# A change to a kernel

A Trainium2 kernel in raw Bass. Each change is traced through the code before it is run; then its result is given, and at the end why.

## The inputs

From the reference program:

~~~python
D_MODEL = 1024
BATCH = 1
SEQ = 256
DEPTH = 1
CTX_LEN = 256
GRID_W = 64
D_CONV = 1024
CONV_W = 3
N_Q_HEADS = 8
N_KV_HEADS = 2
HEAD_DIM = 128
GROUP = N_Q_HEADS // N_KV_HEADS
ROPE_THETA = 10000.0
D_FF = 2816
Q_BLOCK = 128
EPS = 1e-6
N_MOD = 9
Q_W = N_Q_HEADS * HEAD_DIM
KV_W = N_KV_HEADS * HEAD_DIM
PIECE_WIDTHS = (D_CONV, D_CONV, D_CONV, Q_W, KV_W, KV_W, 2 * D_MODEL)
D_IN = int(sum(PIECE_WIDTHS))
SPLITS = tuple(int(s) for s in np.cumsum(PIECE_WIDTHS)[:-1])
DEPTH_2 = 2
CHUNK = 64
A_HEADS = 4
A_WIDTH = D_MODEL
A_HEAD_DIM = A_WIDTH // A_HEADS
CONV_WIDTH = 4
B_HEADS = 8
B_WIDTH = D_MODEL
B_HEAD_DIM = B_WIDTH // B_HEADS
SB_BLOCK = 128
POOL_WINDOWS = (2, 4, 8, 16)
C_GROUPS = len(POOL_WINDOWS)
C_WIDTH = 2 * D_MODEL
C_GROUP_DIM = C_WIDTH // C_GROUPS
N_EVEN = (DEPTH_2 + 1) // 2
N_ODD = DEPTH_2 // 2
EVEN_SPLITS = [A_WIDTH] * 5 + [A_HEADS] * 2 + [B_WIDTH] * 4
EVEN_IN = sum(EVEN_SPLITS)
EVEN_OUT = A_WIDTH + B_WIDTH
ODD_IN = 2 * C_WIDTH
def setup_inputs(seed=0):
    out = dict(first_inputs(seed))
    for name, value in second_inputs(seed + 1).items():
        if name != "x":
            out[name + "_2"] = value
    return out
def setup_inputs(seed=0):
    import zlib
    import numpy as np
    out = dict(_drawn_inputs(seed))
    spreads = {}
    factors = {'q_norm_g': 8.0,
     'k_norm_g': 8.0,
     'post_norm_g_2': 2.909,
     'bias_i_2': 64.0,
     'head_norm_g_2': 4.2}
    for name, (base, spread) in spreads.items():
        noise = np.random.default_rng([zlib.crc32(name.encode()), seed]).standard_normal(out[name].shape)
        drawn = base * np.exp(spread * noise) if base else spread * noise
        out[name] = __import__('jax').numpy.asarray(drawn.astype(out[name].dtype))
    for name, factor in factors.items():
        out[name] = (out[name] * factor).astype(out[name].dtype)
    return out
~~~

## The kernel

This version passes the check below. Parts that the changes do not touch are left out, as marked.

~~~python
from contextlib import ExitStack
import numpy as np
import concourse.bass as bass
from concourse import mybir
F32 = mybir.dt.float32
F32R = mybir.dt.float32r
ALU = mybir.AluOpType
ACT = mybir.ActivationFunctionType
AX = mybir.AxisListType.X
D = 1024
T = 256
DFF = 2816
EPS = 1e-6
NEG = -1e30
WR = 6
SR = 4
LOOK = 3
NS = 6
LANES = 3
LAG = 2
VEC = {}
_at = 0
for _name, _n in (("n1", 8), ("n2", 8), ("n3", 8), ("fin", 8), ("pre0", 8), ("pre1", 8), ("post0", 8),
                  ("post1", 8), ("hn", 8), ("conv", 24), ("bmod", 72), ("cqk", 64), ("psc", 16),
                  ("qg", 1), ("kg", 1), ("c", 16), ("bi", 1), ("bf", 1)):
    VEC[_name] = (_at, _at + _n)
    _at += _n
NVEC = _at
CON = {}
_at = 0
for _name, _n in (("id", 128), ("one", 128), ("perm", 128), ("tri", 128), ("m01", 128), ("nst", 128),
                  ("nca", 128), ("sel", 512), ("cos", 256), ("sin", 256), ("cnt", 26), ("eps", 1),
                  ("hot", 16)):
    CON[_name] = (_at, _at + _n)
    _at += _n
NCON = _at
def constants():
    c = np.zeros((128, NCON), np.float32)
    def put(name, a):
        c[:, CON[name][0]:CON[name][0] + a.shape[1]] = a
# ... lines 41 to 64 left out
    put("cnt", np.tile(np.array(cnt, np.float32)[None, :], (128, 1)))
# ... lines 66 to 71 left out
class Queue:
    def __init__(self, sem):
        self.sem, self.n, self.ops, self.seen = sem, 0, [], {}
    def wait(self, toks):
        for s, v in toks:
            if self.seen.get(id(s), 0) < v:
                self.seen[id(s)] = v
                self.ops.append(lambda e, s=s, v=v: e.wait_ge(s, v))
    def __call__(self, fn, *toks, mark=True):
        self.wait(toks)
        if not mark:
            self.ops.append(fn)
            return None
        self.n += 1
        self.ops.append(lambda e, s=self.sem: fn(e).then_inc(s, 1))
        return (self.sem, self.n)
    def now(self):
        return (self.sem, self.n)
    def play(self, e):
        for op in self.ops:
            op(e)
class Ring:
    def __init__(self, aps, free=()):
        self.aps, self.n, self.free = aps, 0, [list(free) for _ in aps]
    def take(self):
        n = len(self.aps)
        i = next((self.n + j) % n for j in range(n) if self.free[(self.n + j) % n] is not None)
        self.n = i + 1
        free = self.free[i]
        self.free[i] = None
        return i, self.aps[i], free
    def give(self, i, *toks):
        self.free[i] = list(toks)
class Act:
    def __init__(self, h, l):
        self.h, self.l, self.tok = h, l, [[] for _ in range(h.shape[1])]
        self.ctx = [[] for _ in range(h.shape[1])]
def build_program(nc, w, out):
    with ExitStack() as ctx:
        def sem(name):
            return ctx.enter_context(nc.semaphore(name))
        def sbuf(st, name, shape, dt=F32):
            return st.enter_context(nc.sbuf_tensor(name, shape, dt))
# ... lines 115 to 119 left out
        V = sbuf(ctx, "V", [128, NVEC])
        C = sbuf(ctx, "C", [128, NCON])
        X = sbuf(ctx, "X", [128, 8, 512])
        W = sbuf(ctx, "W", [128, WR, 4, 256])
        WH = sbuf(ctx, "WH", [128, SR, 4, 256], F32R)
        WL = sbuf(ctx, "WL", [128, SR, 4, 256], F32R)
        XH = sbuf(ctx, "XH", [128, 8, 512], F32R)
        XL = sbuf(ctx, "XL", [128, 8, 512], F32R)
        TS = sbuf(ctx, "TS", [128, NS, 512])
        SQ = sbuf(ctx, "SQ", [128, 3, 512])
        RS = sbuf(ctx, "RS", [128, 2, 512])
        MOD = sbuf(ctx, "MOD", [128, 72, 2])
        AM = sbuf(ctx, "AM", [128, 3, 2, 8])
        GM = sbuf(ctx, "GM", [128, 2, 2, 8])
        SC = sbuf(ctx, "SC", [128, 16])
        AC0 = sbuf(ctx, "AC0", [128, 4, 256])
        P = ctx.enter_context(nc.psum_tensor("P", [128, 8, 512], F32))
        def vec(name, i=0, n=1):
            return V[:, VEC[name][0] + i:VEC[name][0] + i + n]
        def con(name, a=0, b=None, rows=128):
            s, e = CON[name]
            return C[0:rows, s + a:(e if b is None else s + b)]
        fg = Ring([P[:, i, :] for i in range(4)])
        bg = Ring([P[:, i, :] for i in range(4, 7)])
        ts = Ring([TS[:, i, :] for i in range(NS)])
        sq = Ring([SQ[:, i, :] for i in range(3)])
        rs = Ring([RS[:, i, :] for i in range(2)])
        NB = P[:, 7, :]
        nb_free = [[]]
        def load(i, dst, src, q=act):
            q(lambda e: e.dma_start(dst, src).then_inc(s_in[i], 16), mark=False)
            return (s_in[i], 16)
        t_v = load(0, V[:, :], w["vecs"])
        t_c = load(1, C[:, :], w["consts"])
        t_x, t_cx = (s_in[2], 16), (s_in[3], 16)
        def load_x():
            load(2, X[:, :, 256:512], w["xt"].rearrange("(k p) t -> p k t", p=128), sp)
            load(3, X[:, :, 0:256], w["ctxt"].rearrange("(k p) t -> p k t", p=128), sp)
        class Stream:
            def __init__(self):
                self.specs = []
                self.loaded = self.split = self.used = self.nsplit = 0
                self.wfree = {}
                self.hl = Ring([i for i in range(SR)])
                self.tok = {}
                self.slot = {}
            def pump(self):
                while self.loaded < len(self.specs) and (
                        self.loaded < WR or (self.loaded - WR) in self.wfree):
                    i = self.loaded
                    s = i % WR
                    src, nk, raw = self.specs[i]
                    n = src.shape[2]
                    sp.wait(self.wfree.get(i - WR, []))
                    sp(lambda e, s=s, src=src, nk=nk, n=n: e.dma_start(W[:, s, 0:nk, 0:n], src)
                       .then_inc(s_w[s], 16), mark=False)
                    self.tok[i] = (s_w[s], 16 * (i // WR + 1))
                    if i == WR - 1:
                        load_x()
                    self.loaded += 1
            def prep(self):
                self.pump()
                while (self.split < self.loaded and self.split < self.used + LOOK + 1):
                    i = self.split
                    src, nk, raw = self.specs[i]
                    if raw:
                        self.split += 1
                        continue
                    if all(f is None for f in self.hl.free):
                        break
                    s, _, free = self.hl.take()
                    a = W[:, i % WR, 0:nk, :]
                    h, l = WH[:, s, 0:nk, :], WL[:, s, 0:nk, :]
                    th = act(lambda e, h=h, a=a: e.activation(h, a, ACT.Copy), self.tok[i], *free)
                    tl = dve(lambda e, l=l, a=a, h=h: e.tensor_tensor(l, a, h.bitcast(F32), ALU.subtract),
                             self.tok[i], th, *free)
                    self.wfree[i] = [th, tl]
                    self.slot[i] = (s, h, l, [th, tl])
                    self.split += 1
                    self.pump()
            def take(self):
                self.prep()
                i = self.used
                self.used += 1
                assert i < self.split, "a chunk that isn't ready"
                if self.specs[i][2]:
                    return i, W[:, i % WR, 0:self.specs[i][1], :], None, [self.tok[i]]
                s, h, l, toks = self.slot[i]
                return i, h, l, toks
            def done(self, i, tok):
                if self.specs[i][2]:
                    self.wfree[i] = [tok]
                else:
                    self.hl.give(self.slot[i][0], tok)
                self.prep()
        st = Stream()
        prog = []
        back = []
        turn_at = [0]
        late = []
        def flush():
            while late:
                late.pop(0)()
# ... lines 223 to 233 left out
        def drain():
            while back:
                tick()
        def chunks_of(wt, r0, nk, c0, n=256, raw=False):
            out_ = []
            k = 0
# ... lines 240 to 244 left out
            return out_
        def gemm(wt, r0, nk, c0, xa, cols, evict, transposed=True, x0=0):
            specs = chunks_of(wt, r0, nk, c0)
            a, b = cols
            def run():
                flush()
                x = xa()
                ng = 2 if transposed else (b - a) // 128
                slots = [fg.take() for _ in range(ng)]
                k0 = 0
                for src, m, _ in specs:
                    i, h, l, toks = st.take()
                    pe.wait(toks)
                    for j in range(ng):
                        _, ps, free = slots[j]
                        pe.wait(free)
                        for k in range(m):
                            kk = k0 + k
                            pe.wait(x.tok[x0 + kk])
                            if a == 0:
                                pe.wait(x.ctx[x0 + kk])
                            last = kk == nk - 1
                            if transposed:
                                o = ps[:, 0:b - a]
                                trip = [(h[:, k, j * 128:j * 128 + 128], x.h[:, x0 + kk, a:b]),
                                        (h[:, k, j * 128:j * 128 + 128], x.l[:, x0 + kk, a:b]),
                                        (l[:, k, j * 128:j * 128 + 128], x.h[:, x0 + kk, a:b])]
                            else:
                                o = ps[:, 0:256]
                                ta = a + j * 128
                                trip = [(x.h[:, x0 + kk, ta:ta + 128], h[:, k, :]),
                                        (x.h[:, x0 + kk, ta:ta + 128], l[:, k, :]),
                                        (x.l[:, x0 + kk, ta:ta + 128], h[:, k, :])]
                            for n, (s_, m_) in enumerate(trip):
                                fin = last and n == 2
                                t = pe(lambda e, f=(kk == 0 and n == 0), g=fin, o=o, s_=s_, m_=m_:
                                       e.matmul(o, s_, m_, start=f, stop=g),
                                       mark=fin or (n == 2 and k == m - 1 and j == ng - 1))
                        if last:
                            tok = t
                            give = evict(j, o, tok)
                            fg.give(slots[j][0], *give)
                    st.done(i, pe.now())
                    k0 += m
                    tick()
            prog.append((specs, run))
            more(2 if nk > 8 else 1)
        def call(fn):
            prog.append(([], fn))
        def split(src, x, k, cols, toks, then, scale=None):
            h, l = x.h[:, k, cols[0]:cols[1]], x.l[:, k, cols[0]:cols[1]]
            x.tok[k] = None
            th = act(lambda e: e.activation(h, src, ACT.Copy, scale=1.0 if scale is None else scale), *toks)
            def low():
                if scale is None:
                    tl = dve(lambda e: e.tensor_tensor(l, src, h.bitcast(F32), ALU.subtract), th)
                else:
                    tl = dve(lambda e: e.scalar_tensor_tensor(l, src, scale, h.bitcast(F32), ALU.mult,
                                                              ALU.subtract), th)
                x.tok[k] = [th, tl]
                then([th, tl])
            late.append(low)
        class Stats:
            def __init__(self, n, cols):
                self.n, self.i, self.cols = n, 0, cols
                self.o = NB[:, 0:cols]
                self.late = []
            def add(self, srcs, toks):
                s, q, free = sq.take()
                c = 0
                for src, scale in srcs:
                    d = q[:, c:c + src.shape[1]]
                    c += src.shape[1]
                    t = act(lambda e, d=d, src=src, scale=scale: e.activation(d, src, ACT.Square, scale=scale), *toks, *free)
                self.late.append((s, q[:, 0:self.cols], t))
                if len(self.late) > LAG:
                    self.sum()
            def sum(self):
                s, q, t = self.late.pop(0)
                f, g = self.i == 0, self.i == self.n - 1
                if f:
                    pe.wait(nb_free[0])
                self.t = pe(lambda e, o=self.o: e.matmul(o, con("one"), q, start=f, stop=g), t, t_c)
                sq.give(s, self.t)
                self.i += 1
            def finish(self):
                while self.late:
                    self.sum()
            def rstd(self, dim, src=None, t=None):
                own = src is None
                if own:
                    src, t = self.o, self.t
# ... lines 337 to 343 left out
                return s, r, t3, t2
        def normed(xap, xtok, r, rtok, scale, shift, k, cols, to, *free):
            h, l = XH[:, k, cols[0]:cols[1]], XL[:, k, cols[0]:cols[1]]
            s, tmp, tf = ts.take()
            tmp = tmp[:, 0:xap.shape[1]]
            t1 = dve(lambda e, tmp=tmp: e.scalar_tensor_tensor(tmp, xap, scale, r, ALU.mult, ALU.mult), rtok, *xtok, *tf)
            if shift is None:
                th = act(lambda e, tmp=tmp: e.activation(h, tmp, ACT.Copy), t1, *free)
            else:
                th = act(lambda e, tmp=tmp: e.activation(h, tmp, ACT.Identity, bias=shift), t1, *free)
            def low():
                if shift is None:
                    tl = dve(lambda e: e.tensor_tensor(l, tmp, h.bitcast(F32), ALU.subtract), th, *free)
                else:
                    tl = dve(lambda e: e.scalar_tensor_tensor(l, tmp, shift, h.bitcast(F32), ALU.add,
                                                              ALU.subtract), th, *free)
                to[k] += [th, tl]
                ts.give(s, th, tl)
            late.append(low)
        def trail(n):
            while len(late) > n:
                late.pop(0)()
        tsc = act(lambda e: e.activation(SC[:, :], vec("c", 0, 16), ACT.Silu), t_v)
        mod_tok = {}
        acc_free = [[], []]
        mod_todo = []
        def mod_src(g, k):
            src = w["w_mod"][k * 128:k * 128 + 128, g * 1024:g * 1024 + 1024]
            return [(src.rearrange("p (t c) -> p t c", c=256), 4, True)]
        def mods_first(g):
            specs = [x for k in range(8) for x in mod_src(g, k)]
            def run():
                two = [bg.take() for _ in range(2)]
                pe.wait([tsc, t_c] + two[0][2] + two[1][2])
                for k in range(8):
                    i, a, _, toks = st.take()
                    pe.wait(toks)
                    for n in range(2):
                        t = pe(lambda e, a=a, k=k, n=n: e.matmul(two[n][1][0:2, :], SC[:, 2 * k:2 * k + 2],
                                                                 a[:, 2 * n:2 * n + 2, :], start=k == 0, stop=k == 7),
                               mark=n == 1)
                    st.done(i, t)
                rows = [ts.take() for _ in range(2)]
                tc = []
                for n in range(2):
                    tc.append(dve(lambda e, n=n: e.tensor_copy(rows[n][1][0:2, :], two[n][1][0:2, :]), t, *rows[n][2]))
                ps = two[0][1]
                for j in range(8):
                    t = pe(lambda e, j=j: e.matmul(ps[:, 2 * j:2 * j + 2],
                                              rows[j // 4][1][0:2, (j % 4) * 128:(j % 4) * 128 + 128],
                                              con("id", 0, 2, 2), start=True, stop=True), *tc)
                for n in range(2):
                    ts.give(rows[n][0], t)
                mod_out(g, ps, (0, 1), t)
                for n in range(2):
                    bg.give(two[n][0], mod_tok[g])
            prog.append((specs, run))
        def mod_out(g, ps, vs, t):
            for v in vs:
                t = dve(lambda e, v=v: e.tensor_tensor(
                    MOD[:, 8 * g:8 * g + 8, v], ps[:, v:v + 15:2], vec("bmod", 8 * g, 8), ALU.add), t, t_v)
            mod_tok[g] = t
        def mod_part(g, k, vs):
            specs = mod_src(g, k)
            def run():
                if k == 0:
                    while mod_todo:
                        tick()
                i, a, _, toks = st.take()
                for v in vs:
                    acc = ACC[v]()
                    c = SC[:, 2 * k + v:2 * k + v + 1]
                    if k == 0:
                        t = dve(lambda e, acc=acc, c=c: e.tensor_scalar(acc, a, c, None, ALU.mult), *toks, tsc, *acc_free[v])
                    else:
                        t = dve(lambda e, acc=acc, c=c: e.scalar_tensor_tensor(acc, a, c, acc, ALU.mult, ALU.add), *toks,
                                acc_free[v])
                    acc_free[v] = t if k < 7 else [t]
                st.done(i, t)
                if k == 7:
                    mod_todo.append(g)
                    back.insert(0, mod_sum(g, vs))
# ... lines 426 to 441 left out
        def mod_list(gs):
            for g in gs:
                for k in range(8):
                    mod_plan.append((g, k, (0, 1) if g < 5 else (0,)))
        def more(n):
            for _ in range(n):
                if mod_plan:
                    mod_part(*mod_plan.pop(0))
        def need(*gs):
            for g in gs:
                while g not in mod_tok:
                    tick()
        def mod(i, k, v):
            return MOD[:, 8 * i + k, v:v + 1]
        def scales(n, name, i):
            for v in range(2 if n < 2 else 1):
                t = dve(lambda e, v=v: e.scalar_tensor_tensor(
                    AM[:, n, v, :], MOD[:, 8 * i:8 * i + 8, v], 1.0, vec(name, 0, 8), ALU.add, ALU.mult),
                    mod_tok[i])
            am_tok[n] = t
        am_tok = {}
        gm_tok = {}
        def gates(n, i):
            for v in range(2 - n):
                t = dve(lambda e, v=v: e.tensor_scalar(
                    GM[:, n, v, :], MOD[:, 8 * i:8 * i + 8, v], 0.5, None, ALU.mult), mod_tok[i])
            gm_tok[n] = t
        hx = Act(XH, XL)
        xs = {}
        x_tok = [[t_x, t_cx] for _ in range(8)]
        pe_mark = {"hx": []}
        def norm_mod(n, i, both):
            def run():
                a = 0 if both else 256
                stt = xs.pop("st", None)
                if stt is None:
                    stt = Stats(8, 512 - a)
                    for k in range(8):
                        stt.add([(X[:, k, a:512], 1.0)], x_tok[k])
                stt.finish()
                free = pe_mark["hx"]
                s, r, f = rs.take()
                t = act(lambda e: e.activation(r[:, a:512], NB[:, 0:512 - a], ACT.Sqrt, scale=1.0 / D,
                                               bias=con("eps")), stt.t, t_c, *f)
                nb_free[0] = [t]
                halves = ((0, (256, 512), hx.tok), (1, (0, 256), hx.ctx))[:2 if both else 1]
                rt = [dve(lambda e, c=c: e.reciprocal(r[:, c[0]:c[1]], r[:, c[0]:c[1]]), t)
                      for _, c, _ in (halves if n == 0 else halves[:1])]
                for k in range(8):
                    hx.tok[k], hx.ctx[k] = [], []
                def one(k, v, c, to, tr):
                    normed(X[:, k, c[0]:c[1]], x_tok[k], r[:, c[0]:c[1]], tr, AM[:, n, v, k:k + 1],
                           mod(i, k, v), k, c, to, am_tok[n], mod_tok[i], *free)
                    trail(2)
                if n == 0:
                    for k in range(8):
                        for (v, c, to), tr in zip(halves, rt):
                            one(k, v, c, to, tr)
                else:
                    for v, c, to in halves:
                        if v == 1:
                            rt = [dve(lambda e, c=c: e.reciprocal(r[:, c[0]:c[1]], r[:, c[0]:c[1]]), t)]
                        for k in range(8):
                            one(k, v, c, to, rt[0])
                flush()
                rs.give(s, *hx.tok[7], *hx.ctx[7])
            return run
        def ffn(win, wout, n, both, hid, square):
# ... lines 510 to 541 left out
            for f0, f1 in ((0, 12), (12, 22)):
                def mark():
                    hid_free[0] = [pe.now()]
                call(mark)
# ... lines 546 to 552 left out
            def end():
                pe_mark["hx"] = [pe.now()]
            call(end)
        def square_of(a):
            def square(k):
                if k == 0:
                    xs["st"] = Stats(8, 512 - a)
                xs["st"].add([(X[:, k, a:512], 1.0)], x_tok[k])
            return square
        def square_twice(k):
            if k == 0:
                xs["st"] = Stats(8, 512)
            xs["st"].add([(X[:, k, 256:512], 1.0), (X[:, k, 256:512], vec("fin", k))], x_tok[k])
        ACC = [lambda: AC0[:, :, :], lambda: ph["acc"][:, :, :]]
        now = lambda: [q.now() for q in (pe, act, dve) if q.n]
        mods_first(0)
        call(lambda: [square_of(0)(k) for k in range(8)])
        mods_first(1)
        call(lambda: scales(0, "n1", 1))
        call(norm_mod(0, 0, True))
        ph = {}
        def open_ffn(tag, n):
            def run():
                s = ExitStack()
                ph["st"] = s
                h = sbuf(s, f"GH{tag}", [128, 12, n], F32R)
                l = sbuf(s, f"GL{tag}", [128, 12, n], F32R)
                ph["hid"] = Act(h, l)
                if n == 512:
                    ph["acc"] = sbuf(s, "AC1", [128, 4, 256])
            return run
        def close():
            ph["st"].close()
        call(open_ffn(1, 512))
        mod_list([2, 3, 4, 5])
# ... lines 588 to 613 left out
        def ev_copy(dst, key, base=0):
            def evict(j, ps, tok):
                t = act(lambda e: e.activation(m[dst][:, base + j, 0:ps.shape[1]], ps, ACT.Copy), tok, *m["f"])
                m[key][base + j] = t
                return [t]
            return evict
        WIN = w["w_in"]
# ... lines 621 to 715 left out
            def missing(i):
                h = i // 2
                return not (("q", h) in m["ready"] and ("k", h // 4, 0) in m["ready"]
                            and ("k", h // 4, T) in m["ready"])
# ... lines 720 to 744 left out
        def start_attention():
            back.append(attention())
# ... lines 747 to 819 left out
        def open_ga():
            gk["f"] = now()
# ... lines 822 to 834 left out
        def reuse():
            m["f"] = [pe.now()]
            m["o2"] = Act(m["y"].h, m["y"].l)
# ... lines 838 to 840 left out
        def marks():
            pe_mark["hx"] = [pe.now()]
# ... lines 843 to 886 left out
        def norm_plain(gain):
            def run():
                stt = xs.pop("st")
                stt.finish()
                s, r, t, _ = stt.rstd(D)
                for k in range(8):
                    hx.tok[k] = []
                    normed(X[:, k, 256:512], x_tok[k], r, t, vec(gain, k), None, k, (256, 512), hx.tok,
                           *pe_mark["hx"])
                    trail(2)
                flush()
                rs.give(s, *hx.tok[7])
# ... lines 899 to 901 left out
        WAB = w["w_in_ab_2"]
        def open_even():
# ... lines 904 to 920 left out
            e["br"] = Ring([X[:, 2 * i:2 * i + 2, 0:256] for i in range(4)], f)
            t = dve(lambda en: en.memset(e["cv"][:, :, :], 0.0), *f)
            e["cr"] = Ring([e["cv"][:, i, :] for i in range(3)], [t])
            e["gz"] = dve(lambda en: en.memset(e["g"][:, :, :], 0.0), *f)
        call(open_even)
        def gate_rows():
            specs = []
            for c in range(2):
                src = WAB[c * 512:c * 512 + 512, 5120:5248].rearrange("(t p) c -> p t c", p=128)
                specs.append((src, 4, True))
            def run():
                fi, ps, free = bg.take()
                fi2, ps2, free2 = bg.take()
                pe.wait(free + free2)
                for c in range(2):
                    i, a, _, toks = st.take()
                    pe.wait(toks)
                    for k in range(4):
                        kk = 4 * c + k
                        pe.wait(hx.tok[kk])
                        for hf, src in ((0, XH), (1, XL)):
                            f, g = kk == 0 and hf == 0, kk == 7 and hf == 1
                            xx = src[:, kk, 256:512].bitcast(F32)
                            pe(lambda en, xx=xx, a=a, f=f, g=g, k=k: en.matmul(
                                ps[0:4, 0:T], a[:, k, 0:4], xx, start=f, stop=g), mark=False)
                            t = pe(lambda en, xx=xx, a=a, f=f, g=g, k=k: en.matmul(
                                ps2[0:4, 0:T], a[:, k, 4:8], xx, start=f, stop=g), mark=True)
                    st.done(i, t)
                back.append(gate_chain(fi, ps, fi2, ps2, t))
            prog.append((specs, run))
        def gate_chain(fi, ps, fi2, ps2, t):
                G = e["g"]
                ig, lf, t2 = G[:, 0, 128:384], G[:, 1, 128:384], G[:, 2, 128:384]
                bi = V[0:4, VEC["bi"][0]:VEC["bi"][1]]
                bf = V[0:4, VEC["bf"][0]:VEC["bf"][1]]
                ti = dve(lambda en, ps=ps: en.tensor_scalar(ig, ps[0:4, 0:T], bi, None, ALU.add), t, e["gz"])
                tf = dve(lambda en: en.tensor_scalar(lf, ps2[0:4, 0:T], bf, None, ALU.add), t, e["gz"])
                bg.give(fi, ti)
                bg.give(fi2, tf)
                ta = act(lambda en: en.activation(t2, lf, ACT.Abs), tf)
                ta = act(lambda en: en.activation(t2, t2, ACT.Exp, scale=-1.0), ta)
                ta = act(lambda en: en.activation(t2, t2, ACT.Ln, bias=1.0), ta)
                tb = dve(lambda en: en.scalar_tensor_tensor(lf, lf, 0.0, t2, ALU.min, ALU.subtract), ta)
                cur = 1
                def doubling(cur, nxt, op, t):
                    for s in (1, 2, 4, 8, 16, 32, 64, 128):
                        t = dve(lambda en, a=cur, b=nxt, s=s: en.tensor_tensor(
                            G[:, b, 128:384], G[:, a, 128:384], G[:, a, 128 - s:384 - s], op), t)
                        cur, nxt = nxt, cur
                    return cur, t
                cur, tb = doubling(1, 3, ALU.add, tb)
                tz = dve(lambda en: en.tensor_tensor(t2, ig, G[:, 1, 128:384], ALU.subtract), tb, ti)
                e["arow"] = tz
                tc = dve(lambda en: en.tensor_copy(G[:, 4, 128:384], t2), tz)
                cur, tc = doubling(4, 3, ALU.max, tc)
                tn = dve(lambda en: en.tensor_scalar(G[:, 4, 128:384], G[:, 4, 128:384], 0.0, -1.0, ALU.max, ALU.mult),
                         tc)
                tm = dve(lambda en: en.tensor_tensor(G[:, 5, 128:384], G[:, 4, 128:384], G[:, 1, 128:384],
                                                     ALU.subtract), tn)
                e["rows"] = tm
                yield
                yield
                yield
                yield
                yield
                fi, ps, free = bg.take()
                for j in range(2):
                    t = pe(lambda en, ps=ps, j=j: en.transpose(ps[:, 4 * j:4 * j + 4], G[:, 2, 128 + 128 * j:256 + 128 * j],
                                                        con("id", 0, 4, 4)), tz, *free)
                t = dve(lambda en, ps=ps: en.tensor_copy(e["at"][:, :, :], ps[:, 0:8].rearrange("p (j h) -> p j h", j=2)), t)
                bg.give(fi, t)
                e["att"] = t
        gate_rows()
        def ev_conv(name, h):
            def evict(j, ps, tok):
                if j == 0:
                    e[name, h] = [*e["buf"][name].take(), []]
                _, b, free, toks = e[name, h]
                ch = (0 if name == "q" else 8) + 2 * h + j
                ci, u, cf = e["cr"].take()
                t0 = act(lambda en: en.activation(u[:, 3:T + 3], ps, ACT.Copy), tok, *cf)
                si, y, sf = ts.take()
                y = y[:, 0:T]
                t = dve(lambda en, y=y: en.tensor_scalar(y, u[:, 0:T], vec("cqk", ch), None, ALU.mult), t0, *sf)
                for c in (1, 2, 3):
                    t = dve(lambda en, y=y, c=c: en.scalar_tensor_tensor(y, u[:, c:c + T], vec("cqk", 16 * c + ch), y,
                                                                    ALU.mult, ALU.add), t)
                e["cr"].give(ci, t)
                o = b[:, j, :]
                ta = act(lambda en, y=y: en.activation(o, y, ACT.Tanh, scale=0.5), t, *free)
                t = dve(lambda en, y=y: en.scalar_tensor_tensor(o, o, 1.0, y, ALU.add, ALU.mult), ta)
                ts.give(si, t)
                toks.append(t)
                return [t0]
            return evict
        def ev_plain(name, h, func=ACT.Copy, scale=1.0):
            def evict(j, ps, tok):
                if j == 0:
# ... lines 1019 to 1035 left out
        def mlstm(h):
# ... lines 1037 to 1041 left out
            G = e["g"]
# ... lines 1043 to 1077 left out
            b4, p4, f4 = bg.take()
            pe.wait(f4 + vt)
            for j in range(2):
                o = p4[:, j * T:j * T + T]
# ... lines 1082 to 1192 left out
        LAT = (256, 512)
# ... lines 1194 to 1234 left out
        def open_post():
            pe_mark["hx"] = [pe.now()]
            e["kf"] = now()
            e["yb"] = X[:, :, 0:256]
# ... lines 1239 to 1261 left out
        WC = w["w_in_c_2"]
        def ev_pool(g, base):
            def evict(j, ps, tok):
                k = base + j
                wdw = 2 << g
                ci, cv, cf = o["cr"].take()
                ta = act(lambda en: en.activation(cv[:, 0, 16:16 + T], ps, ACT.Copy), tok, *cf)
                cur, nxt, t, s = 0, 1, ta, 1
                while s < wdw:
                    t = dve(lambda en, a=cur, b=nxt, s=s: en.tensor_tensor(
                        cv[:, b, 16:16 + T], cv[:, a, 16:16 + T], cv[:, a, 16 - s:16 + T - s], ALU.add), t)
                    cur, nxt = nxt, (2 if nxt == 1 else 1)
                    s *= 2
                si, y, sf = ts.take()
                y = y[:, 0:T]
                off = (0, 1, 4, 11)[g]
                n = wdw - 1
                t1 = dve(lambda en, y=y, cur=cur: en.tensor_tensor(y[:, 0:n], cv[:, cur, 16:16 + n], con("cnt", off, off + n),
                                                     ALU.mult), t, *sf)
                t2 = dve(lambda en, y=y, cur=cur: en.tensor_scalar(y[:, n:T], cv[:, cur, 16 + n:16 + T], 1.0 / wdw, None, ALU.mult),
                         t, *sf)
                t = dve(lambda en, y=y: en.tensor_tensor(y, y, cv[:, 0, 16:16 + T], ALU.subtract), t1, t2)
                o["cr"].give(ci, t)
                p = o["p"][g % 2]
                split(y, p, k, (0, T), [t, *o["pf"][g % 2]], lambda tk: ts.give(si, *tk))
                return [ta]
            return evict
        def ev_z(base):
            def evict(j, ps, tok):
                k = base + j
                t = act(lambda en: en.activation(o["z"][:, k, :], ps, ACT.Silu), tok, *o["zf"][k])
                o["zt"][k] = t
                return [t]
            return evict
        def ev_mix(g, base):
            def evict(j, ps, tok):
                k = base + j
                c = 4 * g + k
                si, y, sf = ts.take()
                y = y[:, 0:T]
                t = dve(lambda en, y=y: en.scalar_tensor_tensor(y, ps, vec("psc", c), o["z"][:, k, :], ALU.mult, ALU.mult),
                        tok, o["zt"][k], *sf)
                o["zf"][k] = [t]
                split(y, o["y"], c, (0, T), [t, *o["f"]], lambda tk: ts.give(si, *tk))
                return [t]
            return evict
        def odd_p(g):
            for i in range(2):
                gemm(WC, 0, 8, 512 * g + 256 * i, lambda: hx, LAT, ev_pool(g, 2 * i))
        odd_p(0)
        for g in range(4):
            for i in range(2):
                gemm(WC, 0, 8, 2048 + 512 * g + 256 * i, lambda: hx, LAT, ev_z(2 * i))
            if g < 3:
                odd_p(g + 1)
            for i in range(2):
                gemm(w["pool_w_2"][g], 0, 4, 256 * i, lambda g=g: o["p"][g % 2], (0, T), ev_mix(g, 2 * i))
            def pm(g=g):
                o["pf"][g % 2] = [pe.now()]
            call(pm)
        def open_post2():
            e["kf"] = now()
        call(open_post2)
        ev, end = post("post1", "yb")
        for i in range(4):
            gemm(w["w_out_c_2"], 0, 16, 256 * i, lambda: o["y"], (0, T), ev(2 * i))
        call(end)
        call(close)
        def store():
            for k in range(8):
                sp(lambda en, k=k: en.dma_start(out[k * 128:k * 128 + 128, :], X[:, k, 256:512]).then_inc(s_out, 16),
                   *x_tok[k], mark=False)
            sp.wait([(s_out, 16 * 8)])
        call(store)
        for specs, _ in prog:
            st.specs += specs
        for _, run in prog:
            run()
        block = ctx.enter_context(nc.Block())
        @block.sync
        def _(en):
            sp.play(en)
        @block.scalar
        def _(en):
            act.play(en)
        @block.vector
        def _(en):
            dve.play(en)
        @block.tensor
        def _(en):
            pe.play(en)
WEIGHTS = ["w_mod", "ffn1_w_in", "ffn1_w_out", "w_in", "w_branch_conv", "w_branch_attn", "w_out", "ffn2_w_in",
           "ffn2_w_out", "w_in_ab_2", "w_out_ab_2", "w_in_c_2", "pool_w_2", "w_out_c_2"]
def vectors(a):
    v = np.zeros((128, NVEC), np.float32)
    def put(name, x):
        s, e = VEC[name]
        v[:, s:e] = np.asarray(x).reshape(e - s, 128).T
    put("n1", a["norm1_g"])
    put("n2", a["norm2_g"])
    put("n3", a["norm3_g"])
# ... lines 1363 to 1380 left out
def kernel(**inputs):
# ... lines 1382 to 1392 left out
    aps = {n: nc.dram_tensor(f"in_{n}", a.shape, mybir.dt.from_np(a.dtype), kind="ExternalInput").ap()
           for n, a in arrays.items()}
    out = nc.dram_tensor("out_x", (D, T), F32, kind="ExternalOutput").ap()
# ... lines 1396 to 1399 left out
~~~

## The check

Each version is built for the chip and then run in the instruction-level simulator with its race detector on. The run must end, and the outputs must be finite and agree with the reference within bounds. A version can fail by a data race, a semaphore race, a deadlock, NaN or inf, wrong values, a read of memory that it has not written, or a refusal by the build. The simulator fills memory that was never written with NaN and refuses most reads of bytes that still belong to an earlier tile.

## Change 1, to the kernel above

~~~diff
--- before.py
+++ after.py
@@ -17,7 +17,6 @@
 LOOK = 3
 NS = 6
 LANES = 3
-LAG = 2
 VEC = {}
 _at = 0
 for _name, _n in (("n1", 8), ("n2", 8), ("n3", 8), ("fin", 8), ("pre0", 8), ("pre1", 8), ("post0", 8),
@@ -174,7 +173,7 @@
                     sp(lambda e, s=s, src=src, nk=nk, n=n: e.dma_start(W[:, s, 0:nk, 0:n], src)
                        .then_inc(s_w[s], 16), mark=False)
                     self.tok[i] = (s_w[s], 16 * (i // WR + 1))
-                    if i == WR - 1:
+                    if i == 3:
                         load_x()
                     self.loaded += 1
             def prep(self):
@@ -188,8 +187,9 @@
                     if all(f is None for f in self.hl.free):
                         break
                     s, _, free = self.hl.take()
-                    a = W[:, i % WR, 0:nk, :]
-                    h, l = WH[:, s, 0:nk, :], WL[:, s, 0:nk, :]
+                    n = src.shape[2]
+                    a = W[:, i % WR, 0:nk, 0:n]
+                    h, l = WH[:, s, 0:nk, 0:n], WL[:, s, 0:nk, 0:n]
                     th = act(lambda e, h=h, a=a: e.activation(h, a, ACT.Copy), self.tok[i], *free)
                     tl = dve(lambda e, l=l, a=a, h=h: e.tensor_tensor(l, a, h.bitcast(F32), ALU.subtract),
                              self.tok[i], th, *free)
@@ -305,8 +305,9 @@
                 then([th, tl])
             late.append(low)
         class Stats:
-            def __init__(self, n, cols):
+            def __init__(self, n, cols, lag=1):
                 self.n, self.i, self.cols = n, 0, cols
+                self.lag, self.m, self.acc = lag, 0, None
                 self.o = NB[:, 0:cols]
                 self.late = []
             def add(self, srcs, toks):
@@ -316,8 +317,23 @@
                     d = q[:, c:c + src.shape[1]]
                     c += src.shape[1]
                     t = act(lambda e, d=d, src=src, scale=scale: e.activation(d, src, ACT.Square, scale=scale), *toks, *free)
-                self.late.append((s, q[:, 0:self.cols], t))
-                if len(self.late) > LAG:
+                q = q[:, 0:self.cols]
+                self.m += 1
+                if self.lag == 1 and self.n == 8:
+                    if self.m == 1:
+                        self.acc = (s, q, t)
+                        return
+                    if self.m < 7:
+                        s0, q0, t0 = self.acc
+                        t = pool(lambda e, q=q: e.tensor_tensor(q0, q0, q, ALU.add), t0, t)
+                        sq.give(s, t)
+                        self.acc = (s0, q0, t)
+                        return
+                    if self.m == 7:
+                        self.late.append(self.acc)
+                        self.n = 3
+                self.late.append((s, q, t))
+                while len(self.late) > self.lag:
                     self.sum()
             def sum(self):
                 s, q, t = self.late.pop(0)
@@ -370,34 +386,62 @@
         def mod_src(g, k):
             src = w["w_mod"][k * 128:k * 128 + 128, g * 1024:g * 1024 + 1024]
             return [(src.rearrange("p (t c) -> p t c", c=256), 4, True)]
-        def mods_first(g):
-            specs = [x for k in range(8) for x in mod_src(g, k)]
-            def run():
-                two = [bg.take() for _ in range(2)]
-                pe.wait([tsc, t_c] + two[0][2] + two[1][2])
+        def mods_first():
+            for c in range(4):
+                specs = []
+                for g in (1, 0):
+                    for r in (0, 512):
+                        src = w["w_mod"][r:r + 512, g * 1024 + c * 256:g * 1024 + c * 256 + 256]
+                        specs.append((src.rearrange("(t p) c -> p t c", p=128), 4, True))
+                def run(c=c):
+                    for g in (1, 0):
+                        bi, ps, bf = bg.take()
+                        pe.wait([tsc] + bf)
+                        for b in range(2):
+                            i, a, _, toks = st.take()
+                            pe.wait(toks)
+                            for k in range(4):
+                                kk = 4 * b + k
+                                for j in range(2):
+                                    o = ps[:, 2 * j:2 * j + 2]
+                                    t = pe(lambda e, o=o, a=a, k=k, kk=kk, j=j: e.matmul(
+                                        o, a[:, k, j * 128:j * 128 + 128], SC[:, 2 * kk:2 * kk + 2],
+                                        start=kk + j == 0, stop=kk + j == 8), mark=k == 3 and j == 1)
+                            st.done(i, t)
+                        for v in range(2):
+                            td = dve(lambda e, ps=ps, v=v, g=g: e.tensor_tensor(
+                                MOD[:, 8 * g + 2 * c:8 * g + 2 * c + 2, v], ps[:, v:v + 3:2],
+                                vec("bmod", 8 * g + 2 * c, 2), ALU.add), t, t_v)
+                            tg = td
+                            if g == 1:
+                                td = dve(lambda e, v=v: e.scalar_tensor_tensor(
+                                    AM[:, 0, v, 2 * c:2 * c + 2], MOD[:, 8 + 2 * c:10 + 2 * c, v], 1.0,
+                                    vec("n1", 2 * c, 2), ALU.add, ALU.mult), td)
+                        bg.give(bi, tg)
+                    mod_tok[0] = mod_tok[1] = am_tok[0] = td
+                    first_norm(c)
+                prog.append((specs, run))
+        def first_norm(c):
+            if c == 0:
+                stt = Stats(8, 512, 2)
                 for k in range(8):
-                    i, a, _, toks = st.take()
-                    pe.wait(toks)
-                    for n in range(2):
-                        t = pe(lambda e, a=a, k=k, n=n: e.matmul(two[n][1][0:2, :], SC[:, 2 * k:2 * k + 2],
-                                                                 a[:, 2 * n:2 * n + 2, :], start=k == 0, stop=k == 7),
-                               mark=n == 1)
-                    st.done(i, t)
-                rows = [ts.take() for _ in range(2)]
-                tc = []
-                for n in range(2):
-                    tc.append(dve(lambda e, n=n: e.tensor_copy(rows[n][1][0:2, :], two[n][1][0:2, :]), t, *rows[n][2]))
-                ps = two[0][1]
-                for j in range(8):
-                    t = pe(lambda e, j=j: e.matmul(ps[:, 2 * j:2 * j + 2],
-                                              rows[j // 4][1][0:2, (j % 4) * 128:(j % 4) * 128 + 128],
-                                              con("id", 0, 2, 2), start=True, stop=True), *tc)
-                for n in range(2):
-                    ts.give(rows[n][0], t)
-                mod_out(g, ps, (0, 1), t)
-                for n in range(2):
-                    bg.give(two[n][0], mod_tok[g])
-            prog.append((specs, run))
+                    stt.add([(X[:, k, :], 1.0)], x_tok[k])
+                stt.finish()
+                s, r, free = rs.take()
+                t = act(lambda e, r=r: e.activation(r, NB, ACT.Sqrt, scale=1.0 / D, bias=con("eps")), stt.t, t_c, *free)
+                nb_free[0] = [t]
+                rt = [dve(lambda e, a=a, r=r: e.reciprocal(r[:, a:a + 256], r[:, a:a + 256]), t) for a in (256, 0)]
+                xs["r"] = (s, r, rt)
+            s, r, rt = xs["r"]
+            for k in (2 * c, 2 * c + 1):
+                hx.tok[k], hx.ctx[k] = [], []
+                for v, (a, b), to in ((0, (256, 512), hx.tok), (1, (0, 256), hx.ctx)):
+                    normed(X[:, k, a:b], [*x_tok[k], am_tok[0]], r[:, a:b], rt[v], AM[:, 0, v, k:k + 1],
+                           mod(0, k, v), k, (a, b), to, am_tok[0])
+                    trail(2)
+            flush()
+            if c == 3:
+                rs.give(s, *hx.tok[7], *hx.ctx[7])
         def mod_out(g, ps, vs, t):
             for v in vs:
                 t = dve(lambda e, v=v: e.tensor_tensor(
@@ -565,11 +609,7 @@
             xs["st"].add([(X[:, k, 256:512], 1.0), (X[:, k, 256:512], vec("fin", k))], x_tok[k])
         ACC = [lambda: AC0[:, :, :], lambda: ph["acc"][:, :, :]]
         now = lambda: [q.now() for q in (pe, act, dve) if q.n]
-        mods_first(0)
-        call(lambda: [square_of(0)(k) for k in range(8)])
-        mods_first(1)
-        call(lambda: scales(0, "n1", 1))
-        call(norm_mod(0, 0, True))
+        mods_first()
         ph = {}
         def open_ffn(tag, n):
             def run():
@@ -927,62 +967,62 @@
             specs = []
             for c in range(2):
                 src = WAB[c * 512:c * 512 + 512, 5120:5248].rearrange("(t p) c -> p t c", p=128)
-                specs.append((src, 4, True))
+                specs.append((src, 4, False))
             def run():
                 fi, ps, free = bg.take()
-                fi2, ps2, free2 = bg.take()
-                pe.wait(free + free2)
+                pe.wait(free)
+                o = ps[0:8, 0:T]
                 for c in range(2):
-                    i, a, _, toks = st.take()
+                    i, h, l, toks = st.take()
                     pe.wait(toks)
                     for k in range(4):
                         kk = 4 * c + k
                         pe.wait(hx.tok[kk])
-                        for hf, src in ((0, XH), (1, XL)):
-                            f, g = kk == 0 and hf == 0, kk == 7 and hf == 1
-                            xx = src[:, kk, 256:512].bitcast(F32)
-                            pe(lambda en, xx=xx, a=a, f=f, g=g, k=k: en.matmul(
-                                ps[0:4, 0:T], a[:, k, 0:4], xx, start=f, stop=g), mark=False)
-                            t = pe(lambda en, xx=xx, a=a, f=f, g=g, k=k: en.matmul(
-                                ps2[0:4, 0:T], a[:, k, 4:8], xx, start=f, stop=g), mark=True)
+                        for n, (u, x) in enumerate(((h, XH), (h, XL), (l, XH))):
+                            t = pe(lambda en, u=u, x=x, k=k, kk=kk, n=n: en.matmul(o, u[:, k, 0:8], x[:, kk, 256:512],
+                                                        start=kk == 0 and n == 0, stop=kk == 7 and n == 2),
+                                   mark=k == 3 and n == 2)
                     st.done(i, t)
-                back.append(gate_chain(fi, ps, fi2, ps2, t))
+                back.append(gate_chain(fi, ps, t))
             prog.append((specs, run))
-        def gate_chain(fi, ps, fi2, ps2, t):
+        def gate_chain(fi, ps, t):
                 G = e["g"]
                 ig, lf, t2 = G[:, 0, 128:384], G[:, 1, 128:384], G[:, 2, 128:384]
                 bi = V[0:4, VEC["bi"][0]:VEC["bi"][1]]
                 bf = V[0:4, VEC["bf"][0]:VEC["bf"][1]]
+                si, tmp, sf = ts.take()
+                tmp = tmp[0:8, 0:T]
+                tt = dve(lambda en, tmp=tmp, ps=ps: en.tensor_copy(tmp, ps[0:8, 0:T]), t, *sf)
                 ti = dve(lambda en, ps=ps: en.tensor_scalar(ig, ps[0:4, 0:T], bi, None, ALU.add), t, e["gz"])
-                tf = dve(lambda en: en.tensor_scalar(lf, ps2[0:4, 0:T], bf, None, ALU.add), t, e["gz"])
-                bg.give(fi, ti)
-                bg.give(fi2, tf)
+                yield
+                tp = pe(lambda en, tmp=tmp, ps=ps: en.matmul(ps[0:4, T:2 * T], con("id", 4, 8, 8), tmp, start=True, stop=True), tt, ti)
+                ts.give(si, tp)
+                tf = dve(lambda en, ps=ps: en.tensor_scalar(lf, ps[0:4, T:2 * T], bf, None, ALU.add), tp, e["gz"])
+                bg.give(fi, ti, tf)
                 ta = act(lambda en: en.activation(t2, lf, ACT.Abs), tf)
                 ta = act(lambda en: en.activation(t2, t2, ACT.Exp, scale=-1.0), ta)
                 ta = act(lambda en: en.activation(t2, t2, ACT.Ln, bias=1.0), ta)
+                yield
                 tb = dve(lambda en: en.scalar_tensor_tensor(lf, lf, 0.0, t2, ALU.min, ALU.subtract), ta)
-                cur = 1
                 def doubling(cur, nxt, op, t):
                     for s in (1, 2, 4, 8, 16, 32, 64, 128):
+                        if s in (4, 32):
+                            yield
                         t = dve(lambda en, a=cur, b=nxt, s=s: en.tensor_tensor(
                             G[:, b, 128:384], G[:, a, 128:384], G[:, a, 128 - s:384 - s], op), t)
                         cur, nxt = nxt, cur
-                    return cur, t
-                cur, tb = doubling(1, 3, ALU.add, tb)
+                    return t
+                tb = yield from doubling(1, 3, ALU.add, tb)
                 tz = dve(lambda en: en.tensor_tensor(t2, ig, G[:, 1, 128:384], ALU.subtract), tb, ti)
                 e["arow"] = tz
                 tc = dve(lambda en: en.tensor_copy(G[:, 4, 128:384], t2), tz)
-                cur, tc = doubling(4, 3, ALU.max, tc)
+                yield
+                tc = yield from doubling(4, 3, ALU.max, tc)
                 tn = dve(lambda en: en.tensor_scalar(G[:, 4, 128:384], G[:, 4, 128:384], 0.0, -1.0, ALU.max, ALU.mult),
                          tc)
                 tm = dve(lambda en: en.tensor_tensor(G[:, 5, 128:384], G[:, 4, 128:384], G[:, 1, 128:384],
                                                      ALU.subtract), tn)
                 e["rows"] = tm
-                yield
-                yield
-                yield
-                yield
-                yield
                 fi, ps, free = bg.take()
                 for j in range(2):
                     t = pe(lambda en, ps=ps, j=j: en.transpose(ps[:, 4 * j:4 * j + 4], G[:, 2, 128 + 128 * j:256 + 128 * j],
@@ -1001,8 +1041,8 @@
                 t0 = act(lambda en: en.activation(u[:, 3:T + 3], ps, ACT.Copy), tok, *cf)
                 si, y, sf = ts.take()
                 y = y[:, 0:T]
-                t = dve(lambda en, y=y: en.tensor_scalar(y, u[:, 0:T], vec("cqk", ch), None, ALU.mult), t0, *sf)
-                for c in (1, 2, 3):
+                t0 = t = act(lambda en, y=y: en.activation(y, ps, ACT.Copy, scale=vec("cqk", 48 + ch)), tok, *sf)
+                for c in (0, 1, 2):
                     t = dve(lambda en, y=y, c=c: en.scalar_tensor_tensor(y, u[:, c:c + T], vec("cqk", 16 * c + ch), y,
                                                                     ALU.mult, ALU.add), t)
                 e["cr"].give(ci, t)
@@ -1278,9 +1318,10 @@
                 n = wdw - 1
                 t1 = dve(lambda en, y=y, cur=cur: en.tensor_tensor(y[:, 0:n], cv[:, cur, 16:16 + n], con("cnt", off, off + n),
                                                      ALU.mult), t, *sf)
-                t2 = dve(lambda en, y=y, cur=cur: en.tensor_scalar(y[:, n:T], cv[:, cur, 16 + n:16 + T], 1.0 / wdw, None, ALU.mult),
+                t2 = dve(lambda en, y=y, cur=cur: en.scalar_tensor_tensor(y[:, n:T], cv[:, cur, 16 + n:16 + T], 1.0 / wdw,
+                                                            cv[:, 0, 16 + n:16 + T], ALU.mult, ALU.subtract),
                          t, *sf)
-                t = dve(lambda en, y=y: en.tensor_tensor(y, y, cv[:, 0, 16:16 + T], ALU.subtract), t1, t2)
+                t = dve(lambda en, y=y: en.tensor_tensor(y[:, 0:n], y[:, 0:n], cv[:, 0, 16:16 + n], ALU.subtract), t1, t2)
                 o["cr"].give(ci, t)
                 p = o["p"][g % 2]
                 split(y, p, k, (0, T), [t, *o["pf"][g % 2]], lambda tk: ts.give(si, *tk))
@@ -1305,15 +1346,15 @@
                 split(y, o["y"], c, (0, T), [t, *o["f"]], lambda tk: ts.give(si, *tk))
                 return [t]
             return evict
-        def odd_p(g):
-            for i in range(2):
-                gemm(WC, 0, 8, 512 * g + 256 * i, lambda: hx, LAT, ev_pool(g, 2 * i))
-        odd_p(0)
+        def odd_p(g, i):
+            gemm(WC, 0, 8, 512 * g + 256 * i, lambda: hx, LAT, ev_pool(g, 2 * i))
+        for i in range(2):
+            odd_p(0, i)
         for g in range(4):
             for i in range(2):
                 gemm(WC, 0, 8, 2048 + 512 * g + 256 * i, lambda: hx, LAT, ev_z(2 * i))
-            if g < 3:
-                odd_p(g + 1)
+                if g < 3:
+                    odd_p(g + 1, i)
             for i in range(2):
                 gemm(w["pool_w_2"][g], 0, 4, 256 * i, lambda g=g: o["p"][g % 2], (0, T), ev_mix(g, 2 * i))
             def pm(g=g):
@@ -1344,6 +1385,9 @@
         @block.scalar
         def _(en):
             act.play(en)
+        @block.gpsimd
+        def _(en):
+            pool.play(en)
         @block.vector
         def _(en):
             dve.play(en)
~~~

### Trace

1. Hunks in order.
- `LAG` goes. `load_x()` fires at `i == 3`. `prep` slices `W`, `WH`, `WL` to `0:n`.
- `Stats` gains `lag`, `m`, `acc` and Pool adds in SQ.
- `mods_first` becomes four pieces (banks 4 to 6, MOD, AM), each calling `first_norm` (X, SQ, NB, RS, TS, XH, XL).
- The old `scales(0)`, squares and `norm_mod(0)` calls go.
- Gates use one bank, split weights and a TS slot. `gate_chain` yields at other places.
- `ev_conv` takes tap 3 on ScalarE. `ev_pool` fuses a subtraction. Odd gemms are interleaved. A gpsimd block plays `pool`.

2. Early x load. Can anything wait on `s_in[2]` before it is issued? The first `pump` emits chunks 0, 1, 2, 3, both x loads, then 4 and 5, with no wait. The first waiting load is chunk 6, on `wfree[0]`. The x loads precede it on `sp`. No cycle arises.

3. Split slices. For a gate chunk n=128, the DMA writes `W[:, s, 0:4, 0:128]`. The activation reads exactly those columns, where a full slice would have taken in columns not loaded for this chunk. `gemm` chunks with n=256 are unchanged. Lambdas bind `h`, `l`, `a`, so changing `n` is harmless.

4. `Stats`, lag 1, n 8. m=1: `acc=(s,q,t)` holds one slot. m=2: Pool adds `q0+q`, waiting the first ACT token and this one, then `sq.give(s, t)`. m=6: the same, with t0 a Pool token, so the Pool read-after-write has a wait. m=7: `late=[acc, 7]`, `n=3`, and `sum` takes acc with start=True. m=8: `late=[7,8]`, sum of 7. `finish` sums 8 with i=2, stop=True. Eight squares are in three matmuls. At most two slots of three are held at once. ACT rewrites a freed slot only after the Pool token; PE waits the Pool token for acc. The operands are SBUF fp32, legal for GpSimd, and PSUM is not touched. `q0` is local to each call. `now()` omits `pool`, but Pool touches only SQ, which is allocated for the whole program.

5. Is `pool` defined? Lines 115 to 119, where the queues are made, are left out and no hunk alters them. The printed lines do not show it; the verdict cannot rest on this. Uses of `LAG` in omitted lines are likewise unseen.

6. `mods_first`, c=0, g=1. Chunks 0 and 1 hold rows 0 to 511 and 512 to 1023, columns 1024 to 1279. kk=0, j=0 has start=True and clears the whole bank's bits. kk=0, j=1 has start False: do columns 2:4 accumulate stale data? The skill's PSUM page says first_mm clears bits over the entire bank in the written quadrants, and all 128 partitions are written; so columns 2:4 find clear bits and overwrite. For kk=1 to 7 both accumulate. stop is true at kk=7, j=1 only; the same page says last_mm has no effect. The token is marked at k=3, j=1, so `t` is real at `st.done` and at the DVE read.

7. Values. `ps[:, v:v+3:2]` gives columns v and v+2, that is j=0 and 1. They go to `MOD[:, 8*g+2*c : +2, v]` with bias `8*g+2*c`. For c=3, g=1: MOD 14:16, and AM `2*c` = 6:8 from MOD `8+2*c` = 14:16. The map equals the old one. AM is written after a wait on the MOD token. `bg.give(bi, tg)` covers both PSUM reads, tg being the later on DVE. The six chunk slots cycle: chunk 6 waits chunk 0's PE token, emitted earlier.

8. `first_norm`, c=0. Lag 2 takes the old route: adds of k=0, 1, 2 leave late of 3, then one is summed; three slots suffice. `r` is a full [128,512], NB is read whole, and reciprocals go to 256:512 and 0:256, matched as `rt[0]` with v=0 and `rt[1]` with v=1. `nb_free` is the Sqrt token. C is covered by `t_c` in `sum` and in the Sqrt.

9. Could `normed` read AM or MOD early? DVE waits `*x_tok[k], am_tok[0]`; the bias read on ACT waits `am_tok[0]` through `*free`. That token is g=0, v=1 of this c, after every AM and MOD write of the piece. The middle trip c=2 writes k=4, 5, and uses MOD 4:6 and AM 4:6, both fresh. c=3 ends with `rs.give` after flush, when `hx.tok[7]` and `hx.ctx[7]` are filled. TS holds at most three slots at a time.

10. Gate matmuls. Stationary `u[:, k, 0:8]` and moving `x[:, kk, 256:512]` are both F32R, out [8,256] fp32. Start falls at kk=0, n=0; stop at kk=7, n=2. Marks at k=3, n=2 give `t`. The three products match the scheme of `gemm`, so precision is comparable.

11. Gate selection. `con("id", 4, 8, 8)` is rows 0:8, columns 4:8; its transpose times tmp yields rows 4 to 7, landing on partitions 0:4 at columns 256:512. Does start=True in that bank hurt the input gate? It clears bits, not data, and PE waits `tt, ti`, the only readers. `tf` waits tp. No bank collision remains, since `bg.give(fi, ti, tf)` covers later users. The TS slot is held across one yield; `ev_conv` gives its own back at once.

12. Yield timing. `e["rows"]` was set on the first tick and `e["att"]` after five yields; now both come after seven. Could `mlstm` fetch them too soon? Its opening lines and `tick` are left out, so this cannot be settled. Each eight-chunk-row gemm gives two ticks, and several gemms must precede a head, which leaves some room. After eight steps of `doubling` data is back in row 1 (and row 4), as before; `yield from` returns `t`. The last `bg.take` depends on slots other generators hold, also unseen.

13. `ev_conv`. The first ACT writes `u[:, 3:T+3]`, the second y = ps × tap 48+ch, within 64 columns. The first DVE op waits the second ACT token, which lies above the first on the same semaphore; the skill's PSUM page calls ScalarE's queue strict FIFO. Taps 0, 1, 2 read `u[:, c:c+T]`; tap 3 was `u[:, 3:T+3]`, which is ps. Returned `[t0]` is the second reader, so PSUM is not released early. A per-partition scale is an ACTIVATE operand; V was waited for by `tsc`.

14. `ev_pool`. For wdw=2, n=1: t2 gives y[1:256] = cv/2 − cv0, and t subtracts on y[0:1] after t1. For wdw=16, n=15 likewise. The algebra is unchanged and each element is subtracted once. Both inputs start at partition 0.

15. Odd order. While z of g runs, pool g+1 writes `p[(g+1)%2]`, whose last reader g−1 was recorded by `pm` earlier. The next gemm's `flush` resolves pending `x.tok[k] = None` before use. `fg` still has two slots per gemm out of four.

16. Weighing. No printed line gives a race, a stale read or a wrong value. Remaining doubts are the unseen `pool` queue and the later `e["rows"]`, either of which would stop the build. The riskiest new access is the ACT bias and AM read in `first_norm`, closed by `mod(0, k, v), k, (a, b), to, am_tok[0])`. The forecast is a pass.

Verdict before the run: it passes the check (chance of passing: 80 in 100).

### Result

The version passed the check.

## Why change 1 passed

A near version failed with a data race:

~~~text
PsumBankConflict: PSUM bank conflict (core 0): PE WRITE(P) and the earlier DVE READ(P) both use PSUM bank 6, partitions 0-31, and nothing orders them: the earlier instruction is DVE instruction #798 and engine PE is only synchronized with DVE instructions through #797.
Prior Instruction I-5328 : DVE TensorScalarPtr wait:S[s_dve]>=793 out=[dt.float32@G_set+128:[[2304, 4], [1, 256]]] in=[dt.float32@P_set+3072:[[4096, 4], [1, 256]], dt.float32@V_set+266:[[268, 4], [1, 1]]] op0=AluOpType.add reverse0=False op1=AluOpType.bypass reverse1=False apply_transpose=False is_tensor_scalar_addr=False is_scalar_tensor_tensor=False is_tensor_tensor_scan=False negate_second_output=False  update:S[s_dve]++1
[cut]
~~~

From that version to this one:

~~~diff
--- before.py
+++ after.py
@@ -996,5 +996,5 @@
                 ti = dve(lambda en, ps=ps: en.tensor_scalar(ig, ps[0:4, 0:T], bi, None, ALU.add), t, e["gz"])
                 yield
-                tp = pe(lambda en, tmp=tmp, ps=ps: en.matmul(ps[0:4, T:2 * T], con("id", 4, 8, 8), tmp, start=True, stop=True), tt)
+                tp = pe(lambda en, tmp=tmp, ps=ps: en.matmul(ps[0:4, T:2 * T], con("id", 4, 8, 8), tmp, start=True, stop=True), tt, ti)
                 ts.give(si, tp)
                 tf = dve(lambda en, ps=ps: en.tensor_scalar(lf, ps[0:4, T:2 * T], bf, None, ALU.add), tp, e["gz"])
~~~

The risky place is the new selection matmul in `gate_chain`. It writes `ps[0:4, T:2 * T]`, while the DVE op that forms `ti` reads `ps[0:4, 0:T]`. The columns are disjoint, but both lie in one PSUM bank and in partitions 0-31. The skill's PSUM page says a TensorE write and a VectorE read in one bank and quadrant collide even at disjoint columns, so ordering must go by bank and quadrant.

The wait list `tt, ti` supplies that order. `tt` alone covers the copy into `tmp`, the true data input, and `ti` is issued just after it. In the near version the list was `tt` only, and the message names the result: PE WRITE against DVE instruction #798, with PE synchronized through #797. The printed #798 is the `ti` op: it is an add from `P_set+3072`, which is bank 6 at 512 words a bank, into G. #797 is the `tt` copy, which the code issues on DVE just before `ti`. The `yield` between the `ti` op and the matmul changes emission order but adds no wait.

Before the change the two gate halves had separate banks, `ps` and `ps2`, with no PE write after the reads until `bg.give`, so no such wait was needed.

Elsewhere, the Pool adds wait `t0, t`, and `first_norm` waits `am_tok[0]`, the last DVE token of its piece.

On a chip. No chip run of this version is shown, and a pass in the simulator leaves that open.

The trace in hindsight. The forecast was right. Step 11 decided it: it noted that PE waits `tt, ti`, "the only readers", which is the real protection, though raised for the data under start=True.

Step 11 is false in "No bank collision remains, since `bg.give(fi, ti, tf)` covers later users": that line orders the bank's next owner, and the collision with this matmul is closed by `ti`.

Step 16 is false in naming the `first_norm` bias and AM read "the riskiest new access"; the near run puts it at the bank shared by `ti` and the matmul.

The other counts hold: seven yields, three matmuls in `Stats`, chunk 6 as first waiting load. Steps 5 and 12 rested on left-out lines; the pass settles that `pool` exists and that `e["rows"]` comes early enough.

To carry over. When two results are packed into one PSUM bank, check that a PE write there waits for every DVE read of that bank and quadrant, including reads of other columns, and not just for the token that carries its data.
